# A change to a kernel

A Trainium2 kernel in Tile. Each change is traced through the code before it is run; then its result is given, and at the end why.

## The inputs

From the reference program:

~~~python
D_MODEL = 2048
BATCH = 1
SEQ = 512
DEPTH = 1
HEAD_DIM = 128
A_Q_HEADS = 8
A_KV_HEADS = 2
A_GROUP = A_Q_HEADS // A_KV_HEADS
WINDOW = 128
A_BLOCK = 128
B_HEADS = 8
GRID_W = 64
WIN_H = 8
WIN_W = 16
Q_COL_BLOCK = 16
K_COL_SPAN = Q_COL_BLOCK + WIN_W
D_FF = 5632
CONV_W = 3
ROPE_THETA = 10000.0
EPS = 1e-6
NEG = -1e30
A_Q_DIM = A_Q_HEADS * HEAD_DIM
A_KV_DIM = A_KV_HEADS * HEAD_DIM
B_DIM = B_HEADS * HEAD_DIM
IN_SPLITS = [A_Q_DIM, A_KV_DIM, A_KV_DIM, B_DIM, B_DIM, B_DIM, D_MODEL, D_MODEL]
IN_COLS = sum(IN_SPLITS)
kernel_name = "hybrid_window_gqa_natten_convglu"
_drawn_inputs = setup_inputs
def setup_inputs(seed: int = 0) -> dict:
    key = jax.random.key(seed)
    ks = jax.random.split(key, 20)
    f32 = jnp.float32
    def nrm(k, shape, scale):
        return jax.random.normal(k, shape, f32) * scale
    L = DEPTH
    return {
        "x": jax.random.normal(ks[0], (BATCH, SEQ, D_MODEL), f32),
        "norm_mix": 1.0 + nrm(ks[1], (L, D_MODEL), 0.02),
        "w_in": nrm(ks[2], (L, D_MODEL, IN_COLS), D_MODEL ** -0.5),
        "a_q_norm": 1.0 + nrm(ks[3], (L, HEAD_DIM), 0.02),
        "a_k_norm": 1.0 + nrm(ks[4], (L, HEAD_DIM), 0.02),
        "a_sink": nrm(ks[5], (L, A_Q_HEADS), 0.5),
        "b_q_norm": 1.0 + nrm(ks[6], (L, HEAD_DIM), 0.02),
        "b_k_norm": 1.0 + nrm(ks[7], (L, HEAD_DIM), 0.02),
        "b_rpb": nrm(ks[8], (L, B_HEADS, 2 * WIN_H - 1, 2 * WIN_W - 1), 0.1),
        "w_branch_a": nrm(ks[9], (L, A_Q_DIM, D_MODEL), A_Q_DIM ** -0.5),
        "w_branch_b": nrm(ks[10], (L, B_DIM, D_MODEL), B_DIM ** -0.5),
        "w_out": nrm(ks[11], (L, D_MODEL, D_MODEL), D_MODEL ** -0.5),
        "norm_ffn": 1.0 + nrm(ks[12], (L, D_MODEL), 0.02),
        "w_up": nrm(ks[13], (L, D_MODEL, 2 * D_FF), D_MODEL ** -0.5),
        "conv_w": nrm(ks[14], (L, CONV_W, 2 * D_FF), CONV_W ** -0.5),
        "conv_b": nrm(ks[15], (L, 2 * D_FF), 0.01),
        "w_down": nrm(ks[16], (L, D_FF, D_MODEL), D_FF ** -0.5),
    }
def setup_inputs(seed=0):
    import zlib
    import numpy as np
    out = dict(_drawn_inputs(seed))
    spreads = {}
    factors = {'norm_mix': 8.0,
     'a_q_norm': 8.0,
     'a_k_norm': 8.0,
     'a_sink': 8.0,
     'b_q_norm': 8.0,
     'b_k_norm': 8.0,
     'b_rpb': 6.726,
     'norm_ffn': 3.904,
     'conv_b': 7.769}
    for name, (base, spread) in spreads.items():
        noise = np.random.default_rng([zlib.crc32(name.encode()), seed]).standard_normal(out[name].shape)
        drawn = base * np.exp(spread * noise) if base else spread * noise
        out[name] = __import__('jax').numpy.asarray(drawn.astype(out[name].dtype))
    for name, factor in factors.items():
        out[name] = (out[name] * factor).astype(out[name].dtype)
    return out
~~~

## The kernel

This version passes the check below. Parts that the changes do not touch are left out, as marked.

~~~python
import math
from collections import deque
from contextlib import ExitStack
from functools import partial
import concourse.bass as bass
import concourse.tile as tile
from concourse import mybir
from concourse.masks import make_identity
from concourse._compat import with_exitstack
F32 = mybir.dt.float32
F32R = mybir.dt.float32r
AF = mybir.ActivationFunctionType
ALU = mybir.AluOpType
AX = mybir.AxisListType
PSUM = bass.MemoryType.PSUM
P = 128
D = 2048
S = 512
NT = S // P
KD = D // P
D_FF = 5632
HD = 128
EPS = 1e-6
ISQ = 1.0 / math.sqrt(HD)
KEPT = (("gffn", 16), ("conv_w", 264), ("conv_b", 88))
SMALLS = (("gqb", 1), ("gkb", 1), ("sink", 8), ("gqa", 128), ("gka", 128),
          ("cos", 256), ("sin", 256), ("mask_a", 384), ("mask_b", 112))
N_SLOTS, N_P, N_TR, AHEAD = 56, 8, 4, 400
FILL, EDGE = 124, 120
ATTENTION_RATE, RATE = 1.25, 3
READY = (2, 4, 6, 9, 12, 15, 16, 16)
C_QA, C_KVA, C_QB, C_KB, C_VB, C_GA, C_GB = 0, 1024, 1536, 2560, 3584, 4608, 6656
@with_exitstack
def trunk_kernel(
    ctx: ExitStack,
    tc: tile.TileContext,
    x_t, w_in, w_branch_a, w_branch_b, w_out, w_up, w_down,
    norm_mix, small_in, bias_b,
    out,
):
    nc = tc.nc
    pool = lambda name, bufs, **kw: ctx.enter_context(tc.tile_pool(name=name, bufs=bufs, **kw))
    const = pool("const", 1)
    small = pool("small", 4)
    fill = pool("fill", 1)
    big = pool("big", 1)
    pool("edge", 1, side="right").tile([P, EDGE], F32, tag="edge", name="edge")
    wst_ctx, att_ctx, f_ctx = ExitStack(), ExitStack(), ExitStack()
    wst = {"p": wst_ctx.enter_context(tc.tile_pool(name="wst", bufs=3, reuse_waits="tile"))}
    attp = lambda name, bufs, **kw: att_ctx.enter_context(tc.tile_pool(name=name, bufs=bufs, **kw))
    att = attp("att", 1, side="right")
    tmp = {"p": attp("tmp", 1, side="right"), "n": 4}
    banks = {
        "mm": attp("pmm", 4, space=PSUM),
        "tr": attp("ptr", N_TR, space=PSUM),
    }
    def slot(dt=F32):
        return big.tile([P, S], dt, tag="s", name="s", bufs=N_SLOTS)
    def scratch():
        return tmp["p"].tile([P, S], F32, tag="t", name="t", bufs=tmp["n"])
    def bank(tag):
        return banks[tag].tile([P, S], F32, tag=tag, name=tag)
    def dma(dst, src):
        tc.keep_in_program_order(nc.sync.dma_start(dst, src))
    def mm(o, l, r, start, stop):
        nc.tensor.matmul(o, l, r, start=start, stop=stop, skip_group_check=True)
    gmix = const.tile([P, KD], F32, tag="gmix", name="gmix")
    dma(gmix, norm_mix)
    warm = const.tile([P, 1], F32, tag="warm", name="warm")
    nc.vector.memset(warm, 0.0)
    nc.scalar.activation(warm, warm, AF.Square)
    ident = const.tile([P, P], F32, tag="ident", name="ident")
    make_identity(nc, ident)
    mhalf = const.tile([P, 16], F32, tag="mhalf", name="mhalf")
    nc.gpsimd.memset(mhalf, -0.5)
    ones = const.tile([P, P], F32, tag="ones", name="ones")
    nc.gpsimd.memset(ones, 1.0)
    nsink = const.tile([P, 8], F32, tag="nsink", name="nsink")
    n_kept = sum(width for _, width in KEPT)
    smalls = const.tile([P, n_kept], F32, tag="smalls", name="smalls")
    fill.tile([P, FILL], F32, tag="fill", name="fill")
    masks = att.tile([P, 1280], F32, tag="masks", name="masks")
    part = {}
    for held, names in ((smalls, KEPT), (masks, SMALLS)):
        at = 0
# ... lines 86 to 93 left out
    def load_smalls():
        dma(smalls, small_in[:, :n_kept])
        dma(masks[:, :small_in.shape[1] - n_kept], small_in[:, n_kept:])
        nc.vector.tensor_scalar(nsink, sink_s, -1.0, None, op0=ALU.mult)
    steps, units, queue = [], [], deque()
    at = {"load": 0, "sums": 0, "prep": 0, "use": 0}
    def step(layout, w, cols, acts, evac, k0=0, nk=KD, before=None, pre=None, post=None, rate=RATE):
        width = sum(n for _, n in cols)
        kpb = 1024 // width
        steps.append(partial(
            run_step, layout, kpb, width, nk, acts, evac, before, pre, post, rate))
        for k in range(0, nk, kpb):
            units.append(Plain(w, k0 + k, kpb, cols))
    class Plain:
        def __init__(self, w, k, kpb, cols):
            self.w, self.k, self.kpb, self.cols = w, k, kpb, cols
        def load(self, pieces=1):
            kpb = self.kpb
            self.raw = wst["p"].tile([P, 1024], F32, tag="raw", name="raw", bufs=3)
            view, c0 = self.raw.rearrange("p (a n) -> p a n", a=kpb), 0
            for c, n in self.cols:
                for a in range(0, kpb, kpb // pieces):
                    b = a + kpb // pieces
                    dma(
                        view[:, a:b, c0:c0 + n],
                        self.w[(self.k + a) * P:(self.k + b) * P, c:c + n].rearrange(
                            "(a p) n -> p a n", p=P))
                c0 += n
        def prep(self, *between, pieces=1):
            self.load(pieces)
            for work in between:
                work()
            hi = wst["p"].tile([P, 1024], F32R, tag="hi", name="hi", bufs=2)
            lo = wst["p"].tile([P, 1024], F32R, tag="lo", name="lo", bufs=2)
            n = 1024 // pieces
            for c in range(0, 1024, n):
                nc.scalar.copy(hi[:, c:c + n], self.raw[:, c:c + n])
                nc.vector.tensor_tensor(
                    lo[:, c:c + n], self.raw[:, c:c + n], hi[:, c:c + n].bitcast(F32),
                    ALU.subtract)
            self.hi = hi.rearrange("p (a n) -> p a n", a=self.kpb)
            self.lo = lo.rearrange("p (a n) -> p a n", a=self.kpb)
    def prep_to(n, between=(), **kw):
        for u in units[at["prep"]:n + 1]:
            if isinstance(u, Product) and u.first > ffn.get("limit", -1):
                break
            u.prep(*between, **kw)
            between = ()
            at["prep"] += 1
        for work in between:
            work()
    def advance(*between):
        prep_to(at["use"] + 1, between)
        for phase, d in (("sums", 2), ("load", 4)):
            while at[phase] < len(products_) and products_[at[phase]].ready(phase, at["use"] + d):
                getattr(products_[at[phase]], phase)()
                at[phase] += 1
        make_early()
    def next_unit():
        u = units[at["use"]]
        at["use"] += 1
        return u
    def run_queued(n):
        with tc.high_priority(offset=AHEAD):
            for _ in range(min(n, len(queue))):
                queue.popleft()()
    def run_step(layout, kpb, width, nk, acts, evac, before, pre, post, rate):
        if pre:
            pre()
        outs = width // P if layout == "f" else NT
        ps = [bank("mm") for _ in range(outs)]
        for kb in range(nk // kpb):
            if before:
                before(kb)
            u = next_unit()
            hi, lo = u.hi, u.lo
            advance()
            run_queued(int((kb + 1) * rate) - int(kb * rate))
            for o in range(outs):
                for a in range(kpb):
                    k = kb * kpb + a
                    ah, al = acts[k]
                    c = slice(o * P, (o + 1) * P)
                    if layout == "f":
                        lh, ll, rh, rl = hi[:, a, c], lo[:, a, c], ah, al
                    else:
                        lh, ll, rh, rl = ah[:, c], al[:, c], hi[:, a], lo[:, a]
                    dst = ps[o] if layout == "f" else ps[o][:, :width]
                    mm(dst, lh, rh, k == 0, False)
                    mm(dst, lh, rl, False, False)
                    mm(dst, ll, rh, False, k == nk - 1)
        for o in range(outs):
# ... lines 186 to 188 left out
    last = {}
    def split(src, alloc=slot, g=None):
        hi, lo = alloc(F32R), alloc(F32R)
        if g is None:
            nc.scalar.copy(hi, src)
            nc.vector.tensor_tensor(lo, src, hi.bitcast(F32), ALU.subtract)
        else:
            last["act"] = nc.scalar.activation(hi, src, AF.Copy, scale=g).ins
            last["dve"] = nc.vector.scalar_tensor_tensor(
                lo, src, g, hi.bitcast(F32), op0=ALU.mult, op1=ALU.subtract).ins
        return hi, lo
    def rs_from(ss, n, count):
        nc.vector.tensor_scalar(ss, ss, 1.0 / count, EPS, op0=ALU.mult, op1=ALU.add)
        nc.gpsimd.tensor_tensor(ss, ss, mhalf[:, :n], ALU.pow)
    def square_sum(name, k, src):
        if k == 0:
            sq = sums[name] = tmp["p"].tile([P, S], F32, tag="sq", name="sq", bufs=1)
            nc.scalar.activation(sq, src, AF.Square)
        else:
            one = scratch()
            nc.scalar.activation(one, src, AF.Square)
            nc.vector.tensor_tensor(sums[name], sums[name], one, ALU.add)
    def row_factor(name):
        sq, b = sums[name], bank("tr" if "tr" in banks else "mm")
        for t in range(NT):
            nc.tensor.matmul(b[:, t:t + 1], sq[:, t * P:(t + 1) * P], ones[:, :1],
                             start=True, stop=True)
        rs = const.tile([P, NT], F32, tag="rs" + name, name="rs")
        nc.vector.tensor_scalar(rs, b[:, :NT], 1.0 / D, EPS, op0=ALU.mult, op1=ALU.add)
        nc.gpsimd.tensor_tensor(rs, rs, mhalf[:, :NT], ALU.pow)
        for t in range(NT):
            dg = scratch()[:, :P]
            nc.vector.tensor_scalar(dg, ident, rs[:, t:t + 1], None, op0=ALU.mult)
            nc.tensor.matmul(b[:, t * P:(t + 1) * P], ones, dg, start=True, stop=True)
        row = const.tile([P, S], F32, tag="row", name="row")
        nc.scalar.copy(row, b)
        return rs, row
    hT, h2T, rows, sums = [], [], {}, {}
    xt, squared = [], []
    def load_xT(n):
        for k in range(len(xt), len(xt) + n):
            xt.append(slot())
            dma(xt[k], x_t[k * P:(k + 1) * P])
    def first_loads():
        load_xT(1)
        hT.append(split(xt[0], g=gmix[:, :1]))
        prep_to(0, pieces=2)
        load_xT(1)
        prep_to(1)
        load_xT(4)
    def split_hT(kb):
        done = len(hT)
        for k in range(done, READY[kb]):
            hT.append(split(xt[k], g=gmix[:, k:k + 1]))
        load_xT(min(READY[min(kb + 3, 7)] , KD) - len(xt))
        if kb == 5:
            load_smalls()
        with tc.issue_after(last["act"]), tc.issue_after(last["dve"]):
            for k in range(len(squared), done):
                squared.append(square_sum("m", k, xt[k]))
        if kb == 7:
            rows["rs"], rows["m"] = row_factor("m")
    def head_square(ps, nh, t, sums):
        raw = att.tile([P, 4, HD], F32, tag="qr", name="qr", bufs=5)
        nc.scalar.activation(raw[:, :nh], ps[:, :nh * HD].rearrange("p (h d) -> p h d", d=HD),
                             AF.Copy, scale=rows["rs"][:, t:t + 1])
        sq = scratch().rearrange("p (h d) -> p h d", d=HD)
        nc.scalar.activation(sq[:, :nh], raw[:, :nh], AF.Square)
        rs = sums[:, t, :nh]
        nc.vector.tensor_reduce(rs, sq[:, :nh], AX.X, ALU.add)
        rs_from(rs, nh, HD)
        return raw
    def head_norm(raw, nh, t, sums):
        nc.vector.tensor_tensor(
            raw[:, :nh], raw[:, :nh],
            sums[:, t, :nh].unsqueeze(2).to_broadcast([P, nh, HD]), ALU.mult)
    def rotary(raw, nh, g, t):
        nc.vector.tensor_tensor(
            raw[:, :nh], raw[:, :nh], g.unsqueeze(1).to_broadcast([P, nh, HD]), ALU.mult)
        r4 = raw.rearrange("p h (two f) -> p h two f", two=2)[:, :nh]
        a = scratch().rearrange("p (h two f) -> p h two f", two=2, f=HD // 2)[:, :nh]
        b = scratch().rearrange("p (h two f) -> p h two f", two=2, f=HD // 2)[:, :nh]
        cs = cos_s[:, t].unsqueeze(1).unsqueeze(1).to_broadcast([P, nh, 2, HD // 2])
        sn = sin_s[:, t].unsqueeze(1).unsqueeze(1).to_broadcast([P, nh, 2, HD // 2])
        nc.vector.tensor_tensor(a, r4, cs, ALU.mult)
        nc.vector.tensor_tensor(b, r4, sn, ALU.mult)
        nc.vector.tensor_tensor(r4[:, :, 0], a[:, :, 0], b[:, :, 1], ALU.subtract)
        nc.vector.tensor_tensor(r4[:, :, 1], a[:, :, 1], b[:, :, 0], ALU.add)
    def heads_T(tiles, h, g=None, grid=False):
        b = bank("tr")
        bv = b.rearrange("p (j r c) -> p r j c", j=4, r=8)
        for t in range(NT):
            o = bv[:, 2 * t:2 * t + 2] if grid else b[:, t * P:(t + 1) * P]
            nc.tensor.transpose(o, tiles[t][:, h], ident)
        return split(b, g=g)
    def row_heads(cols, nh, rotate, finish, on_evac=None, then=(), **kw):
        tiles, sums, res = [None] * NT, small.tile([P, NT, 4], F32, tag="rq", name="rq", bufs=3), [None] * nh
        def evac(t, ps):
            if on_evac:
                on_evac(t, ps)
            tiles[t] = head_square(ps, nh, t, sums)
        def rows_of(t):
            head_norm(tiles[t], nh, t, sums)
            if rotate is not None:
                rotary(tiles[t], nh, rotate, t)
        def head(h):
            res[h] = finish(tiles, h)
        def post():
            queue.extend(partial(rows_of, t) for t in range(NT))
            queue.extend(partial(head, h) for h in range(nh))
            queue.extend(then)
        step("t", w_in, cols, hT, evac, post=post, rate=ATTENTION_RATE, **kw)
        return res
    def split_rows(vh, vl, ps, rs):
        nc.scalar.activation(vh, ps, AF.Copy, scale=rs)
        nc.vector.scalar_tensor_tensor(
            vl, ps, rs, vh.bitcast(F32), op0=ALU.mult, op1=ALU.subtract)
    def v_b(pair):
        raws, res = [], [None] * 2
        def evac(m, ps):
            v = att.tile([P, S], F32, tag="v", name="v", bufs=4)
            nc.scalar.copy(
                v.rearrange("p (j r c) -> p j r c", j=4, r=8),
                ps.rearrange("p (r j c) -> p j r c", j=4, r=8))
            raws.append(v)
        def head(h):
            v = raws[h].rearrange("p (j r c) -> p j r c", j=4, r=8)
            nc.vector.tensor_tensor(
                v, v, rows["m"].rearrange("p (r j c) -> p j r c", j=4, r=8), ALU.mult)
            b = bank("tr")
            for j in range(4):
                nc.tensor.transpose(
                    b[:, j * P:(j + 1) * P], raws[h][:, j * P:(j + 1) * P], ident)
            res[h] = split(b)
        step("f", w_in, [(C_VB + pair * 256, 256)], hT, evac,
             post=lambda: queue.extend(partial(head, h) for h in range(2)),
             rate=ATTENTION_RATE)
        return res
    def kq_b(pair, v):
        def finish(tiles, h):
            return heads_T(tiles, h, gqb if h < 2 else gkb, grid=True)
        def run(i):
            behind(attention_b(pair * 2 + i, res[i], res[2 + i], v[i]))
        res = row_heads(
            [(C_QB + pair * 256, 256), (C_KB + pair * 256, 256)], 4, None, finish,
            then=[partial(run, 0), partial(run, 1)] + [behind] * (pair == 3))
    def kv_a(**kw):
        vh, vl = [], []
        def evac_v(t, ps):
            if t % 2 == 0:
                vh.append(slot(F32R))
                vl.append(slot(F32R))
            half = slice((t % 2) * 256, (t % 2) * 256 + 256)
            split_rows(vh[-1][:, half], vl[-1][:, half], ps[:, 256:], rows["rs"][:, t:t + 1])
        k = row_heads([(C_KVA, 512)], 2, gka, heads_T, on_evac=evac_v, **kw)
        return k, (vh, vl)
    def q_a(half, k, v):
        def run(i):
            behind(attention_a(half * 4 + i, res[i], k, v))
        res = row_heads([(C_QA + half * 512, 512)], 4, gqa, heads_T,
                        then=[partial(run, i) for i in range(4)])
    pending = []
    def behind(finish=None):
        if pending:
            pending.pop()()
        if finish:
            pending.append(finish)
    def attention(dst, q, k, v_at, add_bias, sink_h=None, grid=False):
        nm = small.tile([P, 4], F32, tag="nm", name="nm")
        sm = small.tile([P, 4], F32, tag="sm", name="sm")
        pr, spans = [], []
        for j in range(4):
# ... lines 361 to 368 left out
            s = att.tile([P, 384], F32, tag="p", name="p", bufs=N_P)
# ... lines 370 to 379 left out
        if sink_h is not None:
            es = small.tile([P, 4], F32, tag="es", name="es")
            nc.scalar.activation(es, nm, AF.Exp, bias=sink_s[:, sink_h:sink_h + 1])
            nc.vector.tensor_tensor(sm, sm, es, ALU.add)
        rc = small.tile([P, 4], F32, tag="rc", name="rc")
# ... lines 385 to 389 left out
    def attention_out(dst, pr, spans, v_at, grid):
        acc = bank("tr")
        for kt in range(4):
# ... lines 393 to 399 left out
            ph = att.tile([P, 384], F32R, tag="ph", name="ph", bufs=2)
            pl = att.tile([P, 384], F32R, tag="pl", name="pl", bufs=2)
# ... lines 402 to 408 left out
        res = att.tile([P, S], F32, tag="o", name="o", bufs=2)
# ... lines 410 to 416 left out
    def attention_b(h, q, k, v):
        bias = att.tile([P, 384], F32, tag="bias", name="bias", bufs=2)
        dma(bias, bias_b[:, h * 384:(h + 1) * 384])
        def add_bias(j, k0, n, ps, s):
            off = (k0 - j + 1) * P
            m0, nt = ((0, 2), (32, 3), (32, 3), (80, 2))[j]
            nc.vector.scalar_tensor_tensor(
                s, ps, ISQ, bias[:, off:off + n], op0=ALU.mult, op1=ALU.add)
            s4 = s.rearrange("p (i r c) -> p i r c", i=nt, c=16)
            msk = mb[:, m0:m0 + nt * 16].rearrange("p (i c) -> p i c", c=16)
            nc.vector.tensor_tensor(
                s4, s4, msk.unsqueeze(2).to_broadcast([P, nt, 8, 16]), ALU.add)
        return attention(
            out_b[h], q, k,
            lambda kt: (v[0][:, kt * P:(kt + 1) * P], v[1][:, kt * P:(kt + 1) * P]),
            add_bias, grid=True)
    def attention_a(h, q, k, v):
        g = h // 4
        def add_bias(j, k0, n, ps, s):
            off = (k0 - j + 1) * P
            nc.vector.scalar_tensor_tensor(
                s, ps, ISQ, ma[:, off:off + n], op0=ALU.mult, op1=ALU.add)
        def v_at(kt):
            c = (kt % 2) * 256 + g * P
            return v[0][kt // 2][:, c:c + P], v[1][kt // 2][:, c:c + P]
        return attention(out_a[h], q, k[g], v_at, add_bias, sink_h=h)
    dram = pool("dram", 1, space=bass.MemoryType.DRAM)
    out_a = [dram.tile([P, S], F32, name=f"out_a{h}") for h in range(8)]
    out_b = [dram.tile([P, S], F32, name=f"out_b{h}") for h in range(8)]
    ka, va = kv_a(before=split_hT, pre=first_loads)
    q_a(0, ka, va)
    v = v_b(0)
    q_a(1, ka, va)
    for pair in range(4):
        kq_b(pair, v)
        if pair < 3:
            v = v_b(pair + 1)
    ffn, products_, early, made = {}, [], deque(), deque()
    keep = tc.keep_in_program_order
    class Product:
        def __init__(self, w, first, kept, turn):
            self.w, self.first, self.turn = w, first, turn
            self.kept = dram.tile([P, 4, 256], F32, name=f"sums{first}") if kept else None
            self.made = False
        def ready(self, phase, n):
            return "f" in ffn and not early and self.first <= n
        def load(self):
            f = self.f = ffn["f"].tile([P, 7, 256], F32, tag="f", name="f", bufs=4)
            dma(f[:, 0:2], self.w[:, :, 0])
            dma(f[:, 2], self.w[:, 1, 1])
            if self.made:
                dma(f[:, 3:], self.kept)
            else:
                dma(f[:, 6], self.w[:, 0, 1])
        def sums(self):
            if not self.made:
                f = self.f
                keep(nc.vector.tensor_tensor(
                    f[:, 3:5], f[:, 2::-2], f[:, 6].unsqueeze(1).to_broadcast([P, 2, 256]),
                    ALU.add))
                keep(nc.vector.tensor_tensor(f[:, 5], f[:, 4], f[:, 2], ALU.add))
                keep(nc.vector.tensor_tensor(f[:, 6], f[:, 5], f[:, 1], ALU.add))
        def store(self):
            nc.gpsimd.dma_start(self.kept, self.f[:, 3:])
            self.made = True
        def prep(self, *between):
            self.parts = []
            for b, (tag, n) in enumerate((("a", 4), ("b", 3))):
                if between:
                    between[b]()
                at = 28 if self.turn else 16
                hi, lo = (
                    ffn["w"].tile(
                        [P, n * 256 + 32], F32R, tag=f"{half}{tag}{self.first % 2}",
                        name="w" + half, bufs=1)[:, at:at + n * 256].rearrange(
                            "p (f n) -> p f n", f=n)
                    for half in "hl")
                f = self.f[:, 4 * b:4 * b + n]
                keep(nc.scalar.copy(hi, f))
                keep(nc.vector.tensor_tensor(lo, f, hi.bitcast(F32), ALU.subtract))
                self.parts += [(hi[:, i], lo[:, i]) for i in range(n)]
            for work in between[2:]:
                work()
    def make_early():
        if "f" not in ffn or not early:
            return
        made.append(0)
        if len(made) % 5 == 0:
            return
        n = len(made) - len(made) // 5 - 1
        for move, i in (("store", n - 2), ("sums", n - 1), ("load", n)):
            if 0 <= i < len(early):
                getattr(early[i], move)()
        if n - 2 == len(early) - 1:
            early.clear()
    def quad(tag):
        return ffn["q"].tile([P, 2, S], F32, tag=tag, name=tag, bufs=2)
    def forms(src):
        y = src.rearrange("p j (t n) -> p (j t) n", t=2)
        one, two = (scratch().rearrange("p (t n) -> p t n", t=2) for _ in range(2))
        t = one[:, 0], one[:, 1], two[:, 0], two[:, 1]
        nc.vector.tensor_tensor(
            one, y[:, 3::-3], y[:, 1].unsqueeze(1).to_broadcast([P, 2, 256]), ALU.subtract)
        nc.vector.tensor_tensor(t[2], t[0], y[:, 0], ALU.add)
        nc.vector.tensor_tensor(t[3], t[2], y[:, 2], ALU.subtract)
        res = []
        for v in (y[:, 0], y[:, 2], t[3], t[1], t[0], t[2], y[:, 3]):
            o = slot(F32R)
            nc.scalar.copy(o[:, :256], v)
            nc.vector.tensor_tensor(o[:, 256:], v, o[:, :256].bitcast(F32), ALU.subtract)
            res.append(o)
        return res
    def products(w, c, acts, evac, before=None, kept=()):
        def run():
            ps = []
            for i in range(8):
                if before:
                    before(i)
                u = next_unit()
                for f, (wh, wl) in enumerate(u.parts):
                    if i == 0:
                        ps.append(bank("mm"))
                    a = acts[i][f]
                    for m in range(2):
                        o, s = ps[f][:, m * 256:(m + 1) * 256], slice(m * P, (m + 1) * P)
                        mm(o, wh[:, s], a[:, :256], i == m == 0, False)
                        mm(o, wh[:, s], a[:, 256:], False, False)
                        mm(o, wl[:, s], a[:, :256], False, i == 7 and m == 1)
                advance(*(combine(ps, evac) if i == 7 else ()))
                run_queued(1)
        steps.append(run)
        v = w.rearrange("(d b p) (h n) -> d p b h n", b=2, p=P, h=2)
        for i in range(8):
            u = Product(v[i, :, :, :, c:c + 256], len(units), i in kept, i == 0)
            units.append(u)
            products_.append(u)
            if i in kept:
                early.append(u)
    def combine(ps, evac):
        q1, q2, q4, q5, q7, q6, q3 = [p.rearrange("p (m n) -> p m n", m=2) for p in ps]
        v = lambda: scratch().rearrange("p (m n) -> p m n", m=2)
        top, low, p1, v2 = quad("u"), quad("u"), v(), v()
        left, right = slice(0, 256), slice(256, 512)
        add = lambda *args: keep(nc.vector.tensor_tensor(*args))
        def one():
            keep(nc.scalar.copy(p1, q1))
            add(top[:, :, left], q2, p1, ALU.add)
            keep(nc.scalar.copy(low[:, :, left], q4))
            keep(nc.scalar.copy(low[:, :, right], q5))
        def two():
            add(v2, p1, q6, ALU.subtract)
            add(p1, v2, low[:, :, right], ALU.add)
            keep(nc.vector.scalar_tensor_tensor(
                v2, q7, -1.0, v2, op0=ALU.mult, op1=ALU.subtract))
            add(top[:, :, right], q3, p1, ALU.add)
        def three():
            both = low.rearrange("p m (t n) -> p m t n", t=2)
            add(both, v2.unsqueeze(2).to_broadcast([P, 2, 2, 256]), both, ALU.subtract)
            evac(top, low)
        return one, two, three
    def end_attention():
        run_queued(len(queue))
        behind()
        att_ctx.close()
        ffn["q"] = pool("q", 2, side="right")
        tmp["p"], tmp["n"] = pool("tmp2", 1, side="right"), 3
        ffn["f"] = f_ctx.enter_context(tc.tile_pool(name="f", bufs=4, side="right"))
        banks.clear()
        banks["mm"] = pool("pmm2", 8, space=PSUM)
    ra, sg, merged, oa, ob = {}, {}, [None] * KD, [], []
    def gates(c0, base, evac, **kw):
        step("f", w_in, [(c0 + base * P, 512)], hT, lambda m, ps: evac(base + m, ps), **kw)
    def branch(w, m0, acts, evac, **kw):
        step("f", w, [(m0 * P, 512)], acts, lambda m, ps: evac(m0 + m, ps), nk=8, **kw)
    def sigmoid(m, ps, s):
        nc.vector.tensor_tensor(s, ps, rows["m"], ALU.mult)
        nc.scalar.activation(s, s, AF.Sigmoid)
    half = {}
    def slot_of(tag):
        if tag is None:
            return slot()
        if tag not in half:
            half[tag] = quad(tag)
            return half[tag][:, 0]
        return half.pop(tag)[:, 1]
    def gate_first(store):
        def evac(m, ps):
            tag = ({2: "u", 3: "o"} if store is sg else {2: "a"}).get(m // 4)
            store[m] = slot_of(tag)
            sigmoid(m, ps, store[m])
        return evac
    def gate_after(m, ps):
        s = scratch()
        sigmoid(m, ps, s)
        nc.vector.tensor_tensor(ra[m], ra[m], s, ALU.mult)
    def evac_a(m, ps):
        if m < 12:
            nc.vector.tensor_tensor(ra[m], ps, ra[m], ALU.mult)
        else:
            ra[m] = slot()
            nc.scalar.copy(ra[m], ps)
    def evac_b(m, ps):
        s, r = sg[m], ra[m]
        nc.vector.tensor_tensor(s, ps, s, ALU.mult)
        nc.vector.tensor_tensor(r, r, s, ALU.add)
        merged[m] = split(r)
    def load_parts(src):
        hi, lo = slot(F32R), slot(F32R)
        dma(lo.bitcast(F32), src)
        return hi, lo
    def split_parts(hi, lo):
        raw = lo.bitcast(F32)
        nc.scalar.copy(hi, raw)
        nc.vector.tensor_tensor(lo, raw, hi.bitcast(F32), ALU.subtract)
    def split_out(dst, src):
        for o in src:
            dst.append(load_parts(o))
            split_parts(*dst[-1])
    for blk in range(2):
        gates(C_GA, blk * 4, gate_first(ra))
    def load_a():
        end_attention()
        oa.extend(load_parts(o) for o in out_a)
    def before_gate(kb):
        if kb >= 4:
            for parts in oa[2 * kb - 8:2 * kb - 6]:
                split_parts(*parts)
# ... lines 644 to 646 left out
    gates(C_GA, 12, gate_after)
    def before_b(kb):
        if kb >= 4:
            split_out(ob, out_b[2 * kb - 8:2 * kb - 6])
# ... lines 651 to 654 left out
    x2, h2, scaled = [None] * KD, {}, {}
    total = [dram.tile([P, 2, S], F32, name=f"total{j}") for j in range(KD // 2)]
    def scale_pair(j):
        scaled[j] = quad("a")
        for i in range(2):
            m = 2 * j + i
            nc.scalar.activation(scaled[j][:, i], x2[m], AF.Copy, scale=gffn[:, m:m + 1])
    def form_pair(j):
        if j not in scaled:
            scale_pair(j)
        h2[j] = forms(scaled.pop(j))
    def project_out(n):
        def pre():
            for m in range(4 * n, 4 * n + 4):
                x2[m] = slot()
                dma(x2[m], x_t[m * P:(m + 1) * P])
        def before(kb):
            if n == 1 and kb in (2, 5):
                form_pair(0 if kb == 2 else 1)
            if n == 2 and kb == 3:
                scale_pair(2)
                scale_pair(3)
            if n == 3 and kb in (2, 4, 6, 7):
                form_pair({2: 2, 4: 3, 6: 4, 7: 5}[kb])
            if n == 3 and kb == 7:
                wst_ctx.close()
                ffn["w"] = ctx.enter_context(tc.tile_pool(name="w", bufs=2, reuse_waits="tile"))
                ffn["limit"] = at["use"] + 1
        def evac(o, ps):
            m = 4 * n + o
            nc.vector.tensor_tensor(x2[m], ps, x2[m], ALU.add)
            nc.gpsimd.dma_start(total[m // 2][:, m % 2], x2[m])
            square_sum("f", m, x2[m])
        def post():
            if n == 3:
                ffn["limit"] = len(units)
                prep_to(at["use"] + 1)
                form_pair(6)
                form_pair(7)
        step("f", w_out, [(n * 512, 512)], merged, evac, pre=pre, before=before, post=post)
    for n in range(4):
        project_out(n)
    pairs_ff = D_FF // 256
    act = [dram.tile([P, 2, S], F32, name=f"act{j}") for j in range(pairs_ff)]
    def scale(u):
        keep(nc.vector.tensor_tensor(
            u, u, rows["f"].unsqueeze(1).to_broadcast([P, 2, S]), ALU.mult))
    class Conv:
        def __init__(self, u, idx):
            self.u, self.idx = u, idx
        def middle(self):
            u, self.o, first = self.u, quad("o"), quad("a")
            for m in range(2):
                i = self.idx + m
                keep(nc.scalar.activation(
                    self.o[:, m], u[:, m], AF.Identity, bias=cb[:, i:i + 1], scale=cw[:, i, 1:2]))
                keep(nc.scalar.activation(first[:, m], u[:, m], AF.Copy, scale=cw[:, i, 0:1]))
            nc.gpsimd.dma_start(self.o[:, :, 1:], first[:, :, :S - 1], accum_op=ALU.add)
        def last(self):
            third = quad("a")
            for m in range(2):
                keep(nc.scalar.activation(
                    third[:, m], self.u[:, m], AF.Copy, scale=cw[:, self.idx + m, 2:3]))
            nc.gpsimd.dma_start(self.o[:, :, :S - 1], third[:, :, 1:], accum_op=ALU.add)
    parts = [range(pairs_ff // 2), range(pairs_ff // 2, pairs_ff)]
    acts = [[], []]
    wait = lambda: None
    unfinished = deque([wait, wait])
    def up(s):
        def evac(gate, val):
            g, v = Conv(gate, 2 * s), Conv(val, 44 + 2 * s)
            def silu():
                keep(nc.scalar.activation(g.o, g.o, AF.Silu))
            def out_part():
                keep(nc.vector.tensor_tensor(v.o, g.o, v.o, ALU.mult))
                nc.gpsimd.dma_start(act[s], v.o)
            before, after = unfinished.popleft(), unfinished.popleft()
            queue.extend((
                wait, lambda: (before(), scale(gate)), after, lambda: (g.middle(), g.last()),
                partial(scale, val), v.middle, wait, v.last))
            unfinished.extend((silu, out_part))
        def before(i):
            if s == 0 and i == 5:
                rows["f"] = row_factor("f")[1]
            if s == pairs_ff - 1 and i >= 1:
                load_act(0, i - 1)
                split_act(0, i - 2)
            if s == pairs_ff - 1 and i == 6:
                f_ctx.close()
                wst["p"] = ctx.enter_context(
                    tc.tile_pool(name="wst2", bufs=3, side="right", reuse_waits="tile"))
        products(w_up, s * 256, h2, evac, before=before,
                 kept=range(8) if s in (0, pairs_ff - 1) else (2, 3, 7))
    def load_act(part, n):
        for i in range(2 * (0 <= n < len(parts[part]))):
            acts[part].append(load_parts(act[parts[part][n]][:, i]))
    def split_act(part, n):
        for hi, lo in acts[part][2 * max(n, 0):2 * n + 2]:
            raw = lo.bitcast(F32)
            keep(nc.scalar.copy(hi, raw))
            keep(nc.vector.tensor_tensor(lo, raw, hi.bitcast(F32), ALU.subtract))
    def down(part, n):
        held = []
        def before(kb):
            if part == n == 0:
                load_act(0, kb + 7)
                split_act(0, kb + 6)
                if kb == 9:
                    queue.extend(unfinished)
            if part == 0 and n == 3:
                load_act(1, kb)
                split_act(1, kb - 1)
            if part == 1 and n == 0 and kb == 0:
                split_act(1, len(parts[0]) - 1)
            if kb == 8:
                for j in range(2):
                    held.append(quad("u"))
                    dma(held[j], total[2 * n + j])
        def evac(o, ps):
            m, x = 4 * n + o, held[o // 2]
            nc.vector.tensor_tensor(x[:, o % 2], ps, x[:, o % 2], ALU.add)
            if part == 0:
                if o % 2:
                    nc.gpsimd.dma_start(total[m // 2], x)
            else:
                nc.scalar.dma_start(out[m * P:(m + 1) * P], x[:, o % 2])
        step("f", w_down, [(n * 512, 512)], acts[part], evac, k0=2 * parts[part][0],
             nk=2 * len(parts[part]), before=before, rate=1)
    for s in range(pairs_ff):
        up(s)
    for part in range(2):
        for n in range(4):
            down(part, n)
    for st in steps:
        st()
def kernel(**inputs):
    import numpy as np
# ... lines 792 to 794 left out
    f = np.float32
    cols = lambda v: np.ascontiguousarray(v.reshape(-1, P).T)
    rep = lambda v: np.ascontiguousarray(np.broadcast_to(v.reshape(1, -1), (P, v.size)))
    half = HD // 2
    inv = (10000.0 ** (-np.arange(half) * (2.0 / HD))).astype(f)
    ang = (np.arange(S, dtype=f)[:, None] * inv[None, :]).astype(np.float64)
    tab = lambda v: np.ascontiguousarray(
        v.astype(f).reshape(NT, P, half).transpose(1, 0, 2))
    qi, ki = np.arange(P)[:, None], np.arange(384)[None, :] - P
    mask_a = np.where(np.abs(qi - ki) <= 128, 0.0, -1e30).astype(f)
    def col_mask(j, t0, t1):
        qc = 16 * j + np.arange(P)[:, None] % 16
        kc = 16 * t0 + np.arange(16 * (t1 - t0))[None, :]
        cs = np.clip(qc - 8, 0, 48)
        return np.where((kc >= cs) & (kc < cs + 16), 0.0, -1e30)
    mask_b = np.concatenate(
        [col_mask(0, 0, 2), col_mask(1, 0, 3), col_mask(3, 2, 4)], axis=1).astype(f)
    rq, cq = np.arange(P) // 16, np.arange(P) % 16
    dr = np.arange(8)[None, None, :, None] - rq[:, None, None, None] + 7
    dc = np.clip(16 * (np.arange(3)[None, :, None, None] - 1)
                 + np.arange(16)[None, None, None, :] - cq[:, None, None, None] + 15, 0, 30)
    bias_b = a["b_rpb"][0][:, dr, dc].transpose(1, 0, 2, 3, 4).reshape(P, 8 * 384)
    smalls = {
# ... lines 818 to 837 left out
    args = [nc.dram_tensor(n, v.shape, mybir.dt.from_np(v.dtype), kind="ExternalInput").ap()
            for n, v in arrays.items()]
    args.append(nc.dram_tensor("out_x", (D, S), F32, kind="ExternalOutput").ap())
# ... lines 841 to 845 left out
~~~

## The check

Each version is built for the chip and then run in the instruction-level simulator with its race detector on. The run must end, and the outputs must be finite and agree with the reference within bounds. A version can fail by a data race, a semaphore race, a deadlock, NaN or inf, wrong values, a read of memory that it has not written, or a refusal by the build. The simulator fills memory that was never written with NaN and refuses most reads of bytes that still belong to an earlier tile. Tile gives a tile its slot at its first write; tiles of one tag take their slots in the order in which the code first writes them, while other ready work may be reordered; a deadlock over slots is found when the kernel is built.

## Change 1, to the kernel above

~~~diff
--- before.py
+++ after.py
@@ -45,7 +45,7 @@
     fill = pool("fill", 1)
     big = pool("big", 1)
     pool("edge", 1, side="right").tile([P, EDGE], F32, tag="edge", name="edge")
-    wst_ctx, att_ctx, f_ctx = ExitStack(), ExitStack(), ExitStack()
+    wst_ctx, att_ctx = ExitStack(), ExitStack()
     wst = {"p": wst_ctx.enter_context(tc.tile_pool(name="wst", bufs=3, reuse_waits="tile"))}
     attp = lambda name, bufs, **kw: att_ctx.enter_context(tc.tile_pool(name=name, bufs=bufs, **kw))
     att = attp("att", 1, side="right")
@@ -148,7 +148,6 @@
             while at[phase] < len(products_) and products_[at[phase]].ready(phase, at["use"] + d):
                 getattr(products_[at[phase]], phase)()
                 at[phase] += 1
-        make_early()
     def next_unit():
         u = units[at["use"]]
         at["use"] += 1
@@ -451,34 +450,27 @@
         kq_b(pair, v)
         if pair < 3:
             v = v_b(pair + 1)
-    ffn, products_, early, made = {}, [], deque(), deque()
+    ffn, products_ = {}, []
     keep = tc.keep_in_program_order
     class Product:
-        def __init__(self, w, first, kept, turn):
-            self.w, self.first, self.turn = w, first, turn
-            self.kept = dram.tile([P, 4, 256], F32, name=f"sums{first}") if kept else None
-            self.made = False
+        def __init__(self, w, first, adder, turn):
+            self.w, self.first, self.adder, self.turn = w, first, adder, turn
         def ready(self, phase, n):
-            return "f" in ffn and not early and self.first <= n
+            return "f" in ffn and self.first <= n
         def load(self):
             f = self.f = ffn["f"].tile([P, 7, 256], F32, tag="f", name="f", bufs=4)
             dma(f[:, 0:2], self.w[:, :, 0])
             dma(f[:, 2], self.w[:, 1, 1])
-            if self.made:
-                dma(f[:, 3:], self.kept)
+            dma(f[:, 6], self.w[:, 0, 1])
+        def sums(self):
+            f, add = self.f, lambda *args: keep(self.adder.tensor_tensor(*args, ALU.add))
+            if self.adder is nc.vector:
+                add(f[:, 3:5], f[:, 2::-2], f[:, 6].unsqueeze(1).to_broadcast([P, 2, 256]))
             else:
-                dma(f[:, 6], self.w[:, 0, 1])
-        def sums(self):
-            if not self.made:
-                f = self.f
-                keep(nc.vector.tensor_tensor(
-                    f[:, 3:5], f[:, 2::-2], f[:, 6].unsqueeze(1).to_broadcast([P, 2, 256]),
-                    ALU.add))
-                keep(nc.vector.tensor_tensor(f[:, 5], f[:, 4], f[:, 2], ALU.add))
-                keep(nc.vector.tensor_tensor(f[:, 6], f[:, 5], f[:, 1], ALU.add))
-        def store(self):
-            nc.gpsimd.dma_start(self.kept, self.f[:, 3:])
-            self.made = True
+                add(f[:, 3], f[:, 2], f[:, 6])
+                add(f[:, 4], f[:, 0], f[:, 6])
+            add(f[:, 5], f[:, 4], f[:, 2])
+            add(f[:, 6], f[:, 5], f[:, 1])
         def prep(self, *between):
             self.parts = []
             for b, (tag, n) in enumerate((("a", 4), ("b", 3))):
@@ -497,39 +489,31 @@
                 self.parts += [(hi[:, i], lo[:, i]) for i in range(n)]
             for work in between[2:]:
                 work()
-    def make_early():
-        if "f" not in ffn or not early:
-            return
-        made.append(0)
-        if len(made) % 5 == 0:
-            return
-        n = len(made) - len(made) // 5 - 1
-        for move, i in (("store", n - 2), ("sums", n - 1), ("load", n)):
-            if 0 <= i < len(early):
-                getattr(early[i], move)()
-        if n - 2 == len(early) - 1:
-            early.clear()
     def quad(tag):
         return ffn["q"].tile([P, 2, S], F32, tag=tag, name=tag, bufs=2)
-    def forms(src):
+    def form_sums(src):
         y = src.rearrange("p j (t n) -> p (j t) n", t=2)
         one, two = (scratch().rearrange("p (t n) -> p t n", t=2) for _ in range(2))
         t = one[:, 0], one[:, 1], two[:, 0], two[:, 1]
-        nc.vector.tensor_tensor(
-            one, y[:, 3::-3], y[:, 1].unsqueeze(1).to_broadcast([P, 2, 256]), ALU.subtract)
-        nc.vector.tensor_tensor(t[2], t[0], y[:, 0], ALU.add)
-        nc.vector.tensor_tensor(t[3], t[2], y[:, 2], ALU.subtract)
+        keep(nc.vector.tensor_tensor(
+            one, y[:, 3::-3], y[:, 1].unsqueeze(1).to_broadcast([P, 2, 256]), ALU.subtract))
+        keep(nc.vector.tensor_tensor(t[2], t[0], y[:, 0], ALU.add))
+        keep(nc.vector.tensor_tensor(t[3], t[2], y[:, 2], ALU.subtract))
+        return y, one, two
+    def forms(src):
+        y, one, two = form_sums(src)
         res = []
-        for v in (y[:, 0], y[:, 2], t[3], t[1], t[0], t[2], y[:, 3]):
+        for v in (y[:, 0], y[:, 2], two[:, 1], one[:, 1], one[:, 0], two[:, 0], y[:, 3]):
             o = slot(F32R)
             nc.scalar.copy(o[:, :256], v)
             nc.vector.tensor_tensor(o[:, 256:], v, o[:, :256].bitcast(F32), ALU.subtract)
             res.append(o)
         return res
-    def products(w, c, acts, evac, before=None, kept=()):
+    def products(w, pairs, acts, evac, before=None, on_vector=()):
+        n = len(pairs)
         def run():
             ps = []
-            for i in range(8):
+            for i in range(n):
                 if before:
                     before(i)
                 u = next_unit()
@@ -541,17 +525,15 @@
                         o, s = ps[f][:, m * 256:(m + 1) * 256], slice(m * P, (m + 1) * P)
                         mm(o, wh[:, s], a[:, :256], i == m == 0, False)
                         mm(o, wh[:, s], a[:, 256:], False, False)
-                        mm(o, wl[:, s], a[:, :256], False, i == 7 and m == 1)
-                advance(*(combine(ps, evac) if i == 7 else ()))
+                        mm(o, wl[:, s], a[:, :256], False, i == n - 1 and m == 1)
+                advance(*(combine(ps, evac) if i == n - 1 else ()))
                 run_queued(1)
         steps.append(run)
-        v = w.rearrange("(d b p) (h n) -> d p b h n", b=2, p=P, h=2)
-        for i in range(8):
-            u = Product(v[i, :, :, :, c:c + 256], len(units), i in kept, i == 0)
+        for i in range(n):
+            u = Product(
+                w[pairs[i]], len(units), nc.vector if i in on_vector else nc.gpsimd, i == 0)
             units.append(u)
             products_.append(u)
-            if i in kept:
-                early.append(u)
     def combine(ps, evac):
         q1, q2, q4, q5, q7, q6, q3 = [p.rearrange("p (m n) -> p m n", m=2) for p in ps]
         v = lambda: scratch().rearrange("p (m n) -> p m n", m=2)
@@ -580,7 +562,7 @@
         att_ctx.close()
         ffn["q"] = pool("q", 2, side="right")
         tmp["p"], tmp["n"] = pool("tmp2", 1, side="right"), 3
-        ffn["f"] = f_ctx.enter_context(tc.tile_pool(name="f", bufs=4, side="right"))
+        ffn["f"] = pool("f", 4, side="right")
         banks.clear()
         banks["mm"] = pool("pmm2", 8, space=PSUM)
     ra, sg, merged, oa, ob = {}, {}, [None] * KD, [], []
@@ -695,7 +677,7 @@
     for n in range(4):
         project_out(n)
     pairs_ff = D_FF // 256
-    act = [dram.tile([P, 2, S], F32, name=f"act{j}") for j in range(pairs_ff)]
+    act = [dram.tile([P, 8, 256], F32, name=f"act{j}") for j in range(pairs_ff)]
     def scale(u):
         keep(nc.vector.tensor_tensor(
             u, u, rows["f"].unsqueeze(1).to_broadcast([P, 2, S]), ALU.mult))
@@ -709,80 +691,91 @@
                 keep(nc.scalar.activation(
                     self.o[:, m], u[:, m], AF.Identity, bias=cb[:, i:i + 1], scale=cw[:, i, 1:2]))
                 keep(nc.scalar.activation(first[:, m], u[:, m], AF.Copy, scale=cw[:, i, 0:1]))
-            nc.gpsimd.dma_start(self.o[:, :, 1:], first[:, :, :S - 1], accum_op=ALU.add)
+            keep(nc.gpsimd.dma_start(
+                self.o[:, :, 1:], first[:, :, :S - 1], accum_op=ALU.add))
         def last(self):
             third = quad("a")
             for m in range(2):
                 keep(nc.scalar.activation(
                     third[:, m], self.u[:, m], AF.Copy, scale=cw[:, self.idx + m, 2:3]))
-            nc.gpsimd.dma_start(self.o[:, :, :S - 1], third[:, :, 1:], accum_op=ALU.add)
-    parts = [range(pairs_ff // 2), range(pairs_ff // 2, pairs_ff)]
-    acts = [[], []]
+            keep(nc.gpsimd.dma_start(
+                self.o[:, :, :S - 1], third[:, :, 1:], accum_op=ALU.add))
+    parts = [range(7), range(7, 14), range(14, pairs_ff)]
+    acts = [[], [], []]
     wait = lambda: None
-    unfinished = deque([wait, wait])
+    unfinished = deque([wait, wait, wait])
+    def load_act(part, n):
+        if 0 <= n < len(parts[part]):
+            tiles = [slot(F32R) for _ in range(7)]
+            for o, i in zip(tiles, (0, 2, 7, 5, 4, 6, 3)):
+                dma(o[:, 256:].bitcast(F32), act[parts[part][n]][:, i])
+            acts[part].append(tiles)
+    def split_act(part, n):
+        if 0 <= n < len(parts[part]):
+            for o in acts[part][n]:
+                hi, lo = o[:, :256], o[:, 256:]
+                keep(nc.scalar.copy(hi, lo.bitcast(F32)))
+                keep(nc.vector.tensor_tensor(
+                    lo, lo.bitcast(F32), hi.bitcast(F32), ALU.subtract))
+    def next_part(part, n):
+        load_act(part, n)
+        split_act(part, n - 2)
     def up(s):
         def evac(gate, val):
             g, v = Conv(gate, 2 * s), Conv(val, 44 + 2 * s)
+            made = []
             def silu():
                 keep(nc.scalar.activation(g.o, g.o, AF.Silu))
             def out_part():
                 keep(nc.vector.tensor_tensor(v.o, g.o, v.o, ALU.mult))
-                nc.gpsimd.dma_start(act[s], v.o)
-            before, after = unfinished.popleft(), unfinished.popleft()
+                made.extend(form_sums(v.o))
+            def store():
+                y, one, two = made
+                dma(act[s][:, 0:4], y)
+                dma(act[s][:, 4:6], one)
+                dma(act[s][:, 6:8], two)
+            one, two, three = (unfinished.popleft() for _ in range(3))
             queue.extend((
-                wait, lambda: (before(), scale(gate)), after, lambda: (g.middle(), g.last()),
-                partial(scale, val), v.middle, wait, v.last))
-            unfinished.extend((silu, out_part))
+                wait, lambda: (one(), scale(gate)), two,
+                lambda: (three(), g.middle(), scale(val)), v.middle, wait, g.last, v.last))
+            unfinished.extend((silu, out_part, store))
         def before(i):
             if s == 0 and i == 5:
                 rows["f"] = row_factor("f")[1]
-            if s == pairs_ff - 1 and i >= 1:
-                load_act(0, i - 1)
-                split_act(0, i - 2)
-            if s == pairs_ff - 1 and i == 6:
-                f_ctx.close()
-                wst["p"] = ctx.enter_context(
-                    tc.tile_pool(name="wst2", bufs=3, side="right", reuse_waits="tile"))
-        products(w_up, s * 256, h2, evac, before=before,
-                 kept=range(8) if s in (0, pairs_ff - 1) else (2, 3, 7))
-    def load_act(part, n):
-        for i in range(2 * (0 <= n < len(parts[part]))):
-            acts[part].append(load_parts(act[parts[part][n]][:, i]))
-    def split_act(part, n):
-        for hi, lo in acts[part][2 * max(n, 0):2 * n + 2]:
-            raw = lo.bitcast(F32)
-            keep(nc.scalar.copy(hi, raw))
-            keep(nc.vector.tensor_tensor(lo, raw, hi.bitcast(F32), ALU.subtract))
+            if s == pairs_ff - 1:
+                next_part(0, i - 1)
+        view = w_up.rearrange("(d b p) (h n) -> d p b h n", b=2, p=P, h=2)
+        products(view[:, :, :, :, s * 256:(s + 1) * 256], range(KD // 2), h2, evac,
+                 before=before, on_vector=(0, 5) if s else ())
     def down(part, n):
         held = []
-        def before(kb):
-            if part == n == 0:
-                load_act(0, kb + 7)
-                split_act(0, kb + 6)
-                if kb == 9:
-                    queue.extend(unfinished)
-            if part == 0 and n == 3:
-                load_act(1, kb)
-                split_act(1, kb - 1)
-            if part == 1 and n == 0 and kb == 0:
-                split_act(1, len(parts[0]) - 1)
-            if kb == 8:
+        def before(i):
+            if n == 0:
+                next_part(part, 7 + i)
+            if part == n == 0 and i == 4:
+                run_queued(1)
+            if part == 0 and n == 1 and i == 1:
+                queue.extend(unfinished)
+            if part < 2 and n == 3:
+                next_part(part + 1, i)
+            if part == 2 and i == 4:
                 for j in range(2):
-                    held.append(quad("u"))
+                    held.append(quad("ao"[j]))
                     dma(held[j], total[2 * n + j])
-        def evac(o, ps):
-            m, x = 4 * n + o, held[o // 2]
-            nc.vector.tensor_tensor(x[:, o % 2], ps, x[:, o % 2], ALU.add)
-            if part == 0:
-                if o % 2:
-                    nc.gpsimd.dma_start(total[m // 2], x)
-            else:
-                nc.scalar.dma_start(out[m * P:(m + 1) * P], x[:, o % 2])
-        step("f", w_down, [(n * 512, 512)], acts[part], evac, k0=2 * parts[part][0],
-             nk=2 * len(parts[part]), before=before, rate=1)
+        def evac(*results):
+            for j, r in enumerate(results):
+                if part < 2:
+                    keep(nc.gpsimd.dma_start(total[2 * n + j], r, accum_op=ALU.add))
+                else:
+                    keep(nc.vector.tensor_tensor(r, r, held[j], ALU.add))
+                    nc.scalar.dma_start(
+                        out.rearrange("(j m p) n -> j p m n", m=2, p=P)[2 * n + j], r)
+        view = w_down.rearrange("(d b p) (s h n) -> s d p b h n", b=2, p=P, s=4, h=2)
+        products(view[n], parts[part], acts[part], evac, before=before,
+                 on_vector=(0,) if n in (0, 3) else (0, 3))
     for s in range(pairs_ff):
         up(s)
-    for part in range(2):
+    for part in range(3):
         for n in range(4):
             down(part, n)
     for st in steps:
~~~

### Trace

1. Hunks in order.
 - `f_ctx` and `make_early()` go.
 - `Product`: the DRAM tile `kept`, `store` and `made` go; `load` always fills f[:,0:3] and f[:,6]; `sums` runs on `self.adder`, GpSimd or Vector.
 - `forms` is split; `form_sums` holds three kept Vector adds on two scratch tiles.
 - `products` takes a view, a pair list and a length n.
 - `f` becomes a kernel-long pool on the right; `wst2` goes.
 - `act[j]` becomes [P, 8, 256].
 - Conv accumulate DMAs become kept. There are three parts of 7, 7 and 8; `load_act` fills seven "s" slots per pair.
 - `up` has three `unfinished` items; `store` writes `act` from the Sync queue.
 - `down` uses `products` with `w_down`, accumulates into `total` by DMA, and holds `total` in quads "a" and "o".

2. Removed names. `f_ctx` was used in `end_attention` and `up`; both are rewritten. `early` and `made` were read in `ready`, `make_early` and `products`; all are rewritten. The `made` in `up` is a new list per `evac`. `load_parts` survives for `load_a` and `split_out`. `wst["p"]` has no reader after `wst_ctx.close()`, because every later unit is a `Product`.

3. `load` and `sums`. For `w_up`, `w[pairs[i]]` has axes p, b, h, n, so `self.w[:, :, 0]` is [P, 2, 256], as before. The GpSimd branch gives f3 = f2+f6, f4 = f0+f6, f5 = f4+f2, f6 = f5+f1. The Vector form adds f6 to `f[:, 2::-2]`, which is (f2, f0): the same values. f6 is overwritten last, after both its readers. Every operand is SBUF fp32; the Trainium skill's GPSIMD page bars PSUM and lists elementwise `tensor_tensor` there, so the operands are legal.

4. Is each f tile loaded and summed before `prep`? In unit u, `use` is u+1 when `advance` runs. It preps to u+2, sums to u+3 and loads to u+5. Unit u+2 was summed one advance earlier and loaded three earlier. Tiles loaded but unprepped are u+3, u+4 and u+5: three, with `bufs=4`. At the w_out border, let U be the last w_out unit, so the first product is U+1. `limit = at["use"] + 1` is U+1; that unit is prepped in U's advance, its sums having been traced in U-2's advance. `post` preps U+2, whose sums were traced in U-1's advance (use U, so to U+2). Closed.

5. Weight tiles: the tag uses `first % 2`, and first is the global unit index. A run of 7 units therefore keeps alternating, and unit u+2 reuses u's tag after u's matmuls are traced. Offset 28 + n*256 fits in n*256 + 32.

6. PSUM: `i == m == 0` starts and `i == n - 1 and m == 1` stops, with n = 7 or 8. Seven banks of eight are used, and `combine` is traced in the last advance, before the next step's banks are written. With no unit left at the very end, `prep_to` still runs the three `between` works.

7. Does the order of the seven forms agree? `forms` lists y0, y2, t3, t1, t0, t2, y3. `store` writes y at 0..3, `one` (t0, t1) at 4..5 and `two` (t2, t3) at 6..7. The load indices (0, 2, 7, 5, 4, 6, 3) give y0, y2, t3, t1, t0, t2, y3. They match.

8. Slots "s". h2 holds 8*7 = 56. In up(21), `next_part(0, i - 1)` at i=0 has n=-1 and does nothing; i=1 loads pair 0 into seven slots freed by h2[0], whose last matmuls are i=0's. i=7 loads pair 6 and splits 4. down(0,0) then splits 5 at i=0 and 6 at i=1, before their use at i=5 and 6. Part 0 holds 49. down(0,3) at i=0 loads part 1 pair 0 into the seven slots left by h2[7]; i=1 needs acts[0][0], last read at i=0. Part 2 has eight pairs: seven load in down(1,3), the eighth in down(2,0) at i=0, where 49+7 = 56. Its split falls at i=2, its use at i=7. Every release is traced earlier, so no slot cycle forms.

9. Can the scalar write of `o[:, :256]` hit the old tile? It reads `lo`, which the DMA wrote after that slot's release, so it follows the release by data dependence.

10. The queue. `evac` runs in unit 7's advance and `run_queued(1)` then takes `wait`. In the next up: i=0 silu and scale; i=1 `out_part`; i=2 store, `g.middle`, scale(val); i=3 `v.middle`; i=4 wait; i=5 `g.last`; i=6 `v.last`. The two "u" quads are rewritten at i=7, after all readers. down(0,0) combines at i=6, one unit sooner. Would `v.last` come after the new "u" tiles? `run_queued(1)` before i=4 takes the `wait`, so `g.last` is at 4's turn and `v.last` at i=5. This hazard is answered by that line.

11. The last pair. `queue.extend(unfinished)` at down(0,1) i=1 runs silu at i=1, `out_part` at i=2 and `store` at i=3. act[21] is first loaded in down(2,0). act[0..6], needed in up(21), were stored by up(7).

12. Scratch has three buffers. `form_sums` takes two and keeps them until `store`'s DMA, one turn later; no other scratch is written in between, and `combine` takes its two at the end. In the w_out phase the kept adds wait for scratch freed by earlier `forms` reads, which wait for slots freed by earlier matmuls on Plain weights, whose splits are not kept. No kept instruction precedes something that it needs.

13. Quads "o" and "a". `store` reads v.o before `g.middle` opens the next "o" tiles: `three()` stands first. "a" is taken by g.middle, v.middle, g.last, v.last, two buffers, each DMA'd out before the reuse. In part 2, `quad("ao"[j])` at i=4 takes one of each; the conv is finished and the previous held tile was read in the preceding evac.

14. Does the kept Sync store form a cycle with weight loads? It waits on Vector's `form_sums`, which waits on the accumulate DMAs, which follow GpSimd sums on weights loaded earlier on Sync. All edges point back in trace order.

15. `total`. x2 is written by GpSimd DMAs, then parts 0 and 1 add to the same bytes, then Sync reads. The DMA page warns that an accumulate beside another access of the same bytes loses data, and that queue order is no guarantee. Here all of them name the same Tile DRAM tile, so RAW and WAW dependences carry completion waits. Within one part each `total[j]` is touched once. Accumulate from GpSimd is the SWDGE form that the page requires; no cast occurs.

16. Indices in down: `(s h n)` with s=4, h=2 gives n=256; top covers rows 512n..+255, which is total[2n], and low is total[2n+1]. `out` in `(j m p)` has j=2n+j, matching [P, 2, 512]. Pairs 0..6, 7..13 and 14..21 cover all 22. x2 is in `total` once, read once in part 2.

17. Space: `f`, `q`, `tmp2` and `w` coexist in the up phase before and after; `wst2` and the hold of `f` do not add to that peak.

18. Forecast: no fault was found. The riskiest new access is the accumulate into `total` in DRAM, closed by Tile's tracking of that tile; next is reuse of "u" at down(0,0), closed by `if part == n == 0 and i == 4: run_queued(1)`. Residual risk lies in numeric bounds and in the builder's ordering. A pass is expected.

Verdict before the run: it passes the check (chance of passing: 82 in 100).

### Result

The version passed the check. It also gave the right result on a Trainium2 chip.

## Why change 1 passed

A near version deadlocked:

~~~text
DeadlockException: Deadlock detected!
Tile u_21239 (needed by I-21244, InstTensorCopy from kernel.py::546) is waiting for a slot of tag 'u' (without tag= or offset=, a tile's tag is its name) of pool 'q' (bufs=2); all of that tag's slots are held by u_20756, u_21238.
Tile f_21333 (needed by I-21334, InstDMACopy from kernel.py::64) is waiting for a slot of tag 'f' (without tag= or offset=, a tile's tag is its name) of pool 'f' (bufs=4); all of that tag's slots are held by f_21066, f_21130, f_21188, f_21265.
[cut]
~~~

From that version to this one:

~~~diff
--- before.py
+++ after.py
@@ -753,4 +753,6 @@
             if n == 0:
                 next_part(part, 7 + i)
+            if part == n == 0 and i == 4:
+                run_queued(1)
             if part == 0 and n == 1 and i == 1:
                 queue.extend(unfinished)
~~~

The tightest place is the "u" tag in `down(0, 0)`. `quad` gives it `bufs=2`, and the last pair's `gate` and `val` hold both slots until `g.last` and `v.last` have read them.

After up(21)'s `run_queued(1)` seven items remain. One item per unit would run `g.last` at i=5 and `v.last` only in the `run_queued(1)` after i=6's `advance`. A step of seven calls `combine` inside that very `advance`. The low tile's first write, `keep(nc.scalar.copy(low[:, :, left], q4))`, would then be traced before `v.last`'s kept Scalar read of `val`. Kept program order sets the write first, while its slot waits for that read.

The lines `if part == n == 0 and i == 4:` / `run_queued(1)` pop one more item, so `g.last` runs at i=4 and `v.last` at i=5.

The near version lacks only these lines. Its message fits: u_21239, likely `low`, needed by I-21244, waits for a slot while u_20756, likely `val`, and u_21238, likely `top`, hold both slots. The f_21333 wait is likely a consequence. The rule, from the code and the message: where all of a tag's slots are held and kept order ties the two, the last kept reader of a slot must be traced before the first kept write, on that engine, of the tile that takes the slot. Slot order on the chip in the near version: not run, since the build gave no program.

The trace in hindsight. The forecast was right. Step 10 decided it, naming the line whose absence deadlocked. Step 11 is false: "act[0..6], needed in up(21), were stored by up(7)". Pair s's `store` enters `unfinished` at its evac and is popped by the next evac, so act[6] is stored in up(8), still long before up(21). Step 4's "three" fails at the border: after U's advance, U+2 to U+5 are loaded and unprepped, four, exactly `bufs=4`. Step 12's close on kept order and step 17's space claim were asserted rather than added up; the passing build settles both, and the passing run settles the numeric bounds. Step 15 rested on Tile's tracking of `total`; the passing runs fit that.

To carry over. When a step that drains a one-per-unit queue gets fewer units, recount the trips and check that the last queued reader of each two-slot tag is traced before the kept write that takes its slot.
